# A change to a kernel

A Trainium2 kernel in raw Bass. Each change is traced through the code before it is run; then its result is given, and at the end why.

## The inputs

From the reference program:

~~~python
D_MODEL = 1024
BATCH = 1
SEQ = 512
DEPTH = 1
DEC_BATCH = 8
DEC_SEQ = 4
PAST_LEN = 4096
PAGE_SIZE = 128
D_RNN = D_MODEL
N_LRU_BLOCKS = 16
LRU_BLOCK = D_RNN // N_LRU_BLOCKS
LRU_CONV_W = 4
LRU_C = 8.0
D_CONV = D_MODEL
CONF_CONV_W = 31
N_EXPERTS = 16
N_GROUPS = 4
EXPERTS_PER_GROUP = N_EXPERTS // N_GROUPS
TOP_K = 2
D_EXPERT = D_MODEL // 2
N_IN = 2 * D_RNN + 2 * D_CONV + 2 * D_MODEL
SPLITS = [D_RNN, 2 * D_RNN, 2 * D_RNN + D_CONV, 2 * D_RNN + 2 * D_CONV, 2 * D_RNN + 2 * D_CONV + D_MODEL]
RMS_EPS = 1e-6
LN_EPS = 1e-5
kernel_name = 'hawk_conformer_moe_adaln_step'
~~~

The reference program's inputs, by name, type and shape:

~~~text
x_prompt: float32 [1, 512, 1024]
x_sample: float32 [8, 4, 1024]
state_lru_h: float32 [1, 8, 1024]
state_lru_conv: float32 [1, 8, 3, 1024]
state_conf_conv: float32 [1, 8, 30, 1024]
c_prompt: float32 [1, 1024]
c_sample: float32 [8, 1024]
w_ada: float32 [1, 1024, 6144]
b_ada: float32 [1, 6144]
g_mix: float32 [1, 1024]
g_ffn: float32 [1, 1024]
w_in: float32 [1, 1024, 6144]
b_in: float32 [1, 6144]
lru_conv_w: float32 [1, 4, 1024]
lru_conv_b: float32 [1, 1024]
lru_wa: float32 [1, 16, 64, 64]
lru_ba: float32 [1, 1024]
lru_wx: float32 [1, 16, 64, 64]
lru_bx: float32 [1, 1024]
lru_lambda: float32 [1, 1024]
w_lru_o: float32 [1, 1024, 1024]
conf_conv_w: float32 [1, 31, 1024]
conf_conv_b: float32 [1, 1024]
conf_ln_g: float32 [1, 1024]
conf_ln_b: float32 [1, 1024]
w_conf_o: float32 [1, 1024, 1024]
w_out: float32 [1, 1024, 1024]
w_router: float32 [1024, 16]
b_router: float32 [16]
w_gate: float32 [1, 16, 1024, 512]
w_up: float32 [1, 16, 1024, 512]
w_down: float32 [1, 16, 512, 1024]
g_final: float32 [1024]
~~~

## The kernel

This version passes the check below. Parts that the changes do not touch are left out, as marked.

~~~python
from contextlib import ExitStack
import concourse.bass as bass
from concourse import mybir
F32 = mybir.dt.float32
F32R = mybir.dt.float32r
BF16 = mybir.dt.bfloat16
I32 = mybir.dt.int32
ALU = mybir.AluOpType
ACT = mybir.ActivationFunctionType
AX = mybir.AxisListType.X
P = 128
D = 1024
# ... lines 13 to 21 left out
GC = 4
GW = GC * P
# ... lines 24 to 41 left out
G_U, G_GATE, G_CA, G_CB, G_BL, G_BC = 0, 2, 4, 6, 8, 10
def weight_stream():
    s = [("in", g) for g in (G_CA, G_CB, G_CA + 1, G_CB + 1, G_U, G_U + 1, G_GATE, G_GATE + 1)]
    s += [("in", G_BC), ("co", 0), ("in", G_BC + 1), ("co", 1)]
    s += [("in", G_BL), ("lo", 0), ("in", G_BL + 1), ("lo", 1)]
    return [(kind, g, c) for kind, g in s for c in range(2)]
def build(nc, a):
    stream = weight_stream()
    split_no, split_at = {}, []
    for n, (kind, g, c) in enumerate(stream):
        split_no[n] = len(split_at)
        split_at.append(n)
    HW = GW // 2
    PIECE = KC * HW
    with ExitStack() as ctx:
# ... lines 57 to 92 left out
        def carve(region, at, dims):
# ... lines 94 to 96 left out
            v = region[:, at:at + n]
# ... lines 98 to 104 left out
        ada_w = [[carve(x, at, (KC, 2 * P)) for x, at in two_of] for two_of in
# ... lines 106 to 126 left out
        tt = carve(region_b, 4352 + 2 * GC * T, (2, T))
        ii = carve(region_b, 4352 + 3 * GC * T - 2 * T, (2, T))
# ... lines 129 to 134 left out
        xc = carve(region_d, 4352, (GC, T))
        rec = carve(region_d, 6528, (2, T))
        xc_flat = [region_d[:, 4352 + 2 * h * T:4352 + 2 * (h + 1) * T] for h in range(2)]
        ii_flat, rec_flat = region_b[:, 4352 + 3 * GC * T - 2 * T:4352 + 3 * GC * T], region_d[:, 6528:6528 + 2 * T]
# ... lines 139 to 150 left out
        bg = [carve(region_e, m * T, (T,)) for m in range(GC - 1)] + [carve(region_d, 7616, (T,))]
# ... lines 152 to 185 left out
        hst = sb("hst", [P, 2, GC * NS])
# ... lines 187 to 198 left out
        mod_scr = nc.dram_tensor("mod_scr", (NSEQ, 6 * D), F32, kind="Internal").ap()
        hf_scr = nc.dram_tensor("hf_scr", (T, D), F32, kind="Internal").ap()
        acc_scr = nc.dram_tensor("acc_scr", (T + CAP, D), F32, kind="Internal").ap()
# ... lines 202 to 234 left out
        w_lo_ok = sem("w_lo_ok")
# ... lines 236 to 296 left out
        z_ok = sem("z_ok")
        last_tr = sem("last_tr")
# ... lines 299 to 348 left out
        ov_pe = sem("ov_pe")
        ov_dve = sem("ov_dve")
        ov_act = sem("ov_act")
        ov_st = sem("ov_st")
        ov_done = sem("ov_done")
        hot_ok = sem("hot_ok")
        row_lo_ok = sem("row_lo_ok")
        sum_ps = sem("sum_ps")
        fin_dve = sem("fin_dve")
        fin_act = sem("fin_act")
        gain_ok = sem("gain_ok")
        fin_rstd = sem("fin_rstd")
        fin_ok = sem("fin_ok")
        outs_done = sem("outs_done")
        last_out = sem("last_out")
        hrow_out = sem("hrow_out")
        y_out = [sem(f"y_out{s}") for s in range(2)]
        def cols(w, g):
            return w[0].rearrange("(k p) n -> p k n", p=P)[:, :, g * GW:(g + 1) * GW]
        source = {"in": a["w_in"], "co": a["w_conf_o"], "lo": a["w_lru_o"]}
        piece_of = {key_n: n for n, key_n in enumerate(stream)}
        x_p, x_s = a["x_prompt"][0], a["x_sample"].rearrange("s t d -> (s t) d")
        def x_rows(t):
            return x_s if t == NT - 1 else x_p[t * P:(t + 1) * P, :]
        work = []
        for g in (G_CA, G_CB, G_CA + 1, G_CB + 1, G_U, G_U + 1, G_GATE, G_GATE + 1):
            work += [("in", g, m) for m in range(GC)]
            if g == G_GATE + 1:
                work += [("mean", 0, 0)]
        for h, w in ((0, "co"), (1, "co"), (0, "lo"), (1, "lo")):
            g = (G_BC if w == "co" else G_BL) + h
            for m in range(GC):
                work += [("in", g, m)]
# ... lines 382 to 392 stand in the diff
        ada_after = {3 + c: c for c in range(2 * KC)}
        ada_done = 4 * KC
        units = []
        for e in range(NE + 1):
            if e < NE:
                units += [(w, e, c) for w in ("gate", "up") for c in range(2)]
            if e:
                units += [("down", e - 1, c) for c in range(2)]
        unit_no = {x: n for n, x in enumerate(units)}
        def hi_slot(n):
            return slot[n % SLOTS][:, 0, :]
        def lo_slot(n):
            return slot[n % SLOTS][:, 1, :]
        def raw_slot(n):
            return unit_raw[(n + 2) % RAWS]
        def last_use(n):
            kind, g, c = stream[n]
# ... lines 410 to 416 stand in the diff
            return ps[:, bank(n):bank(n) + 2, 0:HALF]
        def drained(eng, n):
            if n < 0:
                return
            if by_act[n]:
                eng.wait_ge(pair_act, sum(by_act[:n + 1]))
            else:
                eng.wait_ge(pair_dve, n + 1 - sum(by_act[:n + 1]))
        def two(v):
            return v.rearrange("p (h t) -> p h t", h=2)
        def seqs(v):
            return v.rearrange("p (s t) -> p s t", s=NS)
        def sum_banks(t):
            first = (2, 5, 0)[t % 3]
            return [first, first + 1], ps[0:TILES[t], first:first + 2, :]
        def x_bank(t):
            return (0, 2, 4, 0, 2)[t]
        class Chain:
            def __init__(self, eng, s):
                self.eng, self.s, self.n = eng, s, 0
            def do(self, ins):
                ins.then_inc(self.s, 1)
                self.n += 1
                return ins
            def wait(self):
                self.eng.wait_ge(self.s, self.n)
            def wait_but_one(self):
                self.eng.wait_ge(self.s, self.n - 1)
            def link(self, ins):
                self.do(ins)
                self.wait()
        LAST_DMAS = (1 + NS) + (1 + NS)
        block = ctx.enter_context(nc.Block())
        @block.sync
        def _(sp):
            def load(n):
                kind, g, c = stream[n]
                if n >= 2:
                    sp.wait_ge(w_lo_ok, n - 1)
                sp.dma_start(raw[n % 2], source[kind][0].rearrange("(k p) n -> p k n", p=P)
# ... lines 457 to 474 left out
            load_ada(0)
            load_ada(1)
            load_ada(2)
            load(1)
            sp.wait_ge(ada_k, KC)
            sp.wait_ge(x_tr, 2)
            load_ada(3)
            load(2)
            sp.wait_ge(zeroed, 5)
            for r in (1, 2):
                load_bias(r)
            sp.wait_ge(ada_k, 3 * KC)
            sp.dma_start(glu_s, a["conv_states"].rearrange("p (k s t) -> p k s t", k=KC, s=NS)).then_inc(states_in, 16)
            load(3)
            for c in range(2):
                load_ada_more(c)
            for w, src in zip(gate_w, (a["lru_wa"], a["lru_wx"])):
                for b in range(2):
                    sp.dma_start(w[64 * b:64 * b + 64, :, 64 * b:64 * b + 64],
                                 src[0].rearrange("(c b) i j -> b i c j", b=2)[b]).then_inc(bd_in, 16)
            sp.dma_start(wr[:, :, :], a["w_router"].rearrange("(p k) n -> p k n", p=P)).then_inc(bd_in, 16)
            sp.dma_start(br[:, :], a["b_router"].rearrange("(o n) -> o n", o=1).to_broadcast([P, NE]))\
              .then_inc(bd_in, 16)
            for i in range(1, KC):
                if i >= 2:
                    load(2 + i)
                sp.dma_start(acc_scr[(i - 1) * 96:i * 96, :], zero_row[0:96, :]).then_inc(y_clear, 16)
                load_ada_more(2 * i)
                load_ada_more(2 * i + 1)
            sp.dma_start(a["ccs"][0, :, 0:W30 - TS, :], a["state_conf_conv"][0, :, TS:W30, :])\
              .then_inc(outs_done, 16)
            def store_mod(r):
                sp.wait_ge(ada_ok, r)
                for j in range(4):
                    sp.dma_start(mod_scr[:, r * CH + j * GW:r * CH + (j + 1) * GW], mod_r[r][CT * j:CT * j + NSEQ, :])\
                      .then_inc(mod_store, 16)
            rows_at = piece_of[("in", G_BL, 1)] + 1
            for n in range(10, rows_at):
                load(n)
                if n == 11:
                    store_mod(1)
                if n == 13:
                    store_mod(2)
            sp.wait_ge(last_sb, 1)
            sp.dma_start(a["ccp"][0, 0], last_glu[0:W30, :]).then_inc(last_out, 16)
            for s in range(NS):
                sp.dma_start(a["ccs"][0, s, W30 - TS:, :], last_glu[W30 + TS * s:W30 + TS * (s + 1), :])\
                  .then_inc(last_out, 16)
            sp.wait_ge(last_sb, 2)
            sp.dma_start(a["lcp"][0, 0], last_u[0:W3, :]).then_inc(last_out, 16)
            for s in range(NS):
                r = W3 + TS * (s + 1)
                sp.dma_start(a["lcs"][0, s], last_u[r - W3:r, :]).then_inc(last_out, 16)
            for n in range(rows_at, len(stream)):
                load(n)
            sp.wait_ge(mod_store, 16 * 8)
            def spread(dst, j, done):
                src = mod_scr[:, j * D:(j + 1) * D]
                sp.dma_start(dst[:, 0, :], src[0:1, :].to_broadcast([P, D])).then_inc(done, 16)
                sp.dma_start(dst[0:TSAMP, 1, :], src[1:NSEQ, :].unsqueeze(1).to_broadcast([NS, TS, D]))\
                  .then_inc(done, 16)
            sp.wait_ge(last_out, 16 * LAST_DMAS)
            sp.wait_ge(z_ok, 4)
            spread(sh2_bc, 3, bc_in)
            sp.wait_ge(z_lo_ok, 2)
            sp.dma_start(wo[0], cols(a["w_out"], 0)).then_inc(wo_full[0], 16)
            sp.wait_ge(w_lo_ok, len(split_at))
            sp.dma_start(wo[1], cols(a["w_out"], 1)).then_inc(wo_full[1], 16)
            sp.wait_ge(pairs, place[("in", G_BL + 1, GC - 1)] + 1)
            spread(gt1_bc, 2, bc_in)
            spread(g2_bc, 4, bc_in)
            sp.wait_ge(last_sb, 3)
            sp.dma_start(a["hp"][0], last_h[0:1, :]).then_inc(hrow_out, 16)
            sp.dma_start(a["hs"][0], last_h[TS:TS * NS + 1:TS, :]).then_inc(hrow_out, 16)
            sp.wait_ge(pairs, len(work))
# ... lines 550 to 603 left out
        def _(pool):
            g = nc.gpsimd
            ch = Chain(pool, pool_step)
            ch.do(g.memset(ident[:, :], 0.0))
            ch.do(g.memset(tri[:, :], 0.0))
            ch.wait()
# ... lines 610 to 641 left out
            def gate_glu(k):
                n = place[("in", G_CB + k // GC, k % GC)]
                pool.wait_ge(pair_act, sum(by_act[:n + 1]))
                g.tensor_tensor(glu[:, k, W30:], glu[:, k, W30:], sg[:, k % 2, :], ALU.mult).then_inc(conv_ok, 1)
            def split_lo(q):
                pool.wait_ge(w_hi_ok, q + 1)
                g.tensor_tensor(w_lo[:, q % 2], raw[split_at[q] % 2], w_hi[:, q % 2].bitcast(F32), ALU.subtract)\
                 .then_inc(w_lo_ok, 1)
# ... lines 650 to 676 left out
            gate_glu(1)
            split_lo(4)
            gate_glu(2)
            split_lo(5)
            gate_glu(3)
            products(1)
            split_lo(6)
            products(2)
            split_lo(7)
            gate_glu(4)
            split_lo(8)
            gate_glu(5)
            products(3)
            gate_glu(6)
            split_lo(9)
            gate_glu(7)
            pool.wait_ge(y_clear, 16 * (KC - 1))
            g.memset(u[:, :, 0:W3], 0.0).then_inc(us_ok, 1)
            products(4)
            for k in range(1, 4):
                add_block(k)
            split_lo(10)
            split_lo(11)
            products(5)
            add_block(4)
            split_lo(12)
            split_lo(13)
            products(6)
            add_block(5)
            split_lo(14)
            split_lo(15)
            products(7)
            add_block(6)
            split_lo(16)
# ... lines 711 to 718 stand in the diff
                pool.wait_ge(hf_dve, t + 1)
                if t == 0:
                    pool.wait_ge(bc_in, 16 * 6)
                if t < NT - 1:
                    hk = hf[0:n, t % 2, :].rearrange("p (k q) -> p k q", k=KC)
                    g.tensor_tensor(hk, hk, sh2_bc[0:n, t // 4, :].rearrange("p (q k) -> p k q", k=KC), ALU.add)\
                     .then_inc(hf_sum, 1)
                pool.wait_ge(hf_sum, t + 1)
                g.dma_start(hf_scr[t * P:t * P + n, :], hf[0:n, t % 2, :]).then_inc(hf_store[t % 2], 16)
            pool.wait_ge(hf_store[0], 16 * 3)
            pool.wait_ge(hf_store[1], 16 * 2)
            def gather(e, s):
                g.indirect_dma_start(out=xg[s], out_offset=None, in_=hf_scr,
                                     in_offset=bass.IndirectOffsetOnAxis(ap=idx_i[:, e:e + 1], axis=0),
                                     bounds_check=T - 1, oob_is_err=False)\
                 .then_inc(xg_full[s], 16)
            def store(e, s):
                if e:
                    pool.wait_ge(y_store[1 - s], 16 * ((e + 1) // 2))
                g.indirect_dma_start(out=acc_scr, out_offset=bass.IndirectOffsetOnAxis(ap=idx_i[:, e:e + 1], axis=0),
                                     in_=yb[0:CAP, s, :], in_offset=None, bounds_check=T - 1, oob_is_err=False,
                                     compute_op=ALU.add).then_inc(y_store[s], 16)
            pool.wait_ge(lg_ps, NT)
            g.tensor_copy(tok6[:, :, :, 0:2], tokid[:, :, :].unsqueeze(2).to_broadcast([P, NT, NE, 2])).then_inc(tok_ok, 1)
            ch.link(g.iota(tok_tmp, pattern=[[1, T]], base=0, channel_multiplier=0))
            g.tensor_copy(iota_tok, tok_tmp).then_inc(tok_ok, 1)
            for e in range(NE - 2 + XGS):
                if e < NE:
                    if e >= XGS:
                        pool.wait_ge(xgt_ps, e - XGS + 1)
                    pool.wait_ge(idx_ok, e + 1)
                    gather(e, e % XGS)
                if e >= XGS:
                    pool.wait_ge(y_act, e - XGS + 1)
# ... lines 753 to 784 left out
        def _(act):
# ... lines 786 to 800 left out
            act.wait_ge(rms_ask, 1)
            s_.activation(nt1[:, :], ssq[:, :], ACT.Sqrt).then_inc(rms_sqrt, 1)
            act.wait_ge(rstd_ok, 1)
            def xt_copy(t):
                act.wait_ge(x_tr, t + 1)
                s_.activation(hm[:, :, t * P:t * P + TILES[t]],
                              ps[:, x_bank(t):x_bank(t) + 2, :].rearrange("p b (k c) -> p (b k) c", c=P)
                              [:, :, 0:TILES[t]], ACT.Copy).then_inc(xt_act, 1)
            def split_hi(q):
                n = split_at[q]
                act.wait_ge(raw_full[n % 2], 16 * (n // 2 + 1))
                if q >= 2:
                    act.wait_ge(pairs, last_use(split_at[q - 2]) + 1)
                s_.activation(w_hi[:, q % 2], raw[n % 2], ACT.Copy).then_inc(w_hi_ok, 1)
            xt_copy(0)
            split_hi(0)
            xt_copy(2)
            xt_copy(4)
            act.wait_ge(xt_dve, 2)
            act.wait_ge(xt_act, 3)
            for b in range(4):
                act.wait_ge(modt_ok, b + 1)
                k = 2 * b + 1
                s_.activation(hm[:, k, 0:TP], hm[:, k, 0:TP], ACT.Identity, bias=modt[:, k, 0:1],
                              scale=amod[:, k, 0:1]).then_inc(hm_odd, 1)
                act.wait_ge(samples_ok, b + 1)
                act.wait_ge(hm_even, b + 1)
                s_.activation(hm_hi[:, k - 1, :], hm[:, k - 1, :], ACT.Copy).then_inc(hm_hi_ok, 1)
                act.wait_ge(hm_odd, b + 1)
                s_.activation(hm_hi[:, k, :], hm[:, k, :], ACT.Copy).then_inc(hm_hi_ok, 1)
                if b == 2:
                    split_hi(1)
            act.wait_ge(sp_ask, 1)
# ... lines 834 to 839 stand in the diff
                    bias = rt[:, k, R_BIN + g // 2:R_BIN + g // 2 + 1]
                    if g in (G_CA, G_CA + 1):
                        ins = s_.activation(two(glu[:, k, W30:]), pair(n), ACT.Identity, bias=bias)
                    elif g in (G_CB, G_CB + 1):
                        if k >= 2:
                            act.wait_ge(conv_ok, k - 1)
                        ins = s_.activation(two(sg[:, k % 2, :]), pair(n), ACT.Sigmoid, bias=bias)
                    elif g in (G_U, G_U + 1):
                        if k == 0:
                            act.wait_ge(y_clear, 16 * (KC - 1))
                        ins = s_.activation(two(u[:, k, W3:]), pair(n), ACT.Identity, bias=bias)
                    elif g in (G_GATE, G_GATE + 1):
                        ins = s_.activation(two(z[:, k, :]), pair(n), ACT.Gelu_apprx_tanh, bias=bias)
                    else:
                        if m == 0 and g == G_BL + 1:
                            act.wait_ge(merged_ok, GC)
                        elif m == 0 and g != G_BC:
                            act.wait_ge(pair_dve, GC if g == G_BC + 1 else 2 * GC)
# ... lines 858 to 866 stand in the diff
                    ins = s_.activation(two(ii[:, m % 2, :]), pair(n), ACT.Sigmoid, bias=rt[:, k, R_BX:R_BX + 1])
                elif kind == "mean":
                    ins = s_.activation(two(ln_mean), pair(n), ACT.Copy, scale=1.0 / D)
                elif kind == "var":
                    ins = s_.activation(two(ln_rstd), pair(n), ACT.Sqrt, bias=eps_ln[:, :], scale=1.0 / D)
                ins.then_inc(pair_act, 1)
            def squares():
                act.wait_ge(last_tr, 1)
                for k in range(KC):
                    act.wait_ge(cent_ok, k // GC + 1)
                    s_.activation(ln_sq[:, k, :], dc[:, k, :], ACT.Square).then_inc(sq_ok, 1)
            def first_taps(k):
                act.wait_ge(conv_ok, k + 1)
                act.wait_ge(conv_new, 1)
                if k >= 2:
                    act.wait_ge(dc_ok, k - 1)
                taps = rt[:, k, R_CW:R_CW + 2]
                ins = s_.activation(dc[:, k, 0:TP], glu[:, k, 0:TP], ACT.Identity, bias=rt[:, k, R_CB:R_CB + 1],
                                    scale=taps[:, 0:1])
                if k < KC - 1:
                    ins = s_.activation(odd[k], glu[:, k, 1:1 + TP], ACT.Copy, scale=taps[:, 1:2])
                ins.then_inc(tap_ok, 1)
            taps_after = {6: 1, 8: 2, 10: 3, 13: 4, 17: 5, 20: 6, 22: 7}
            def decay(p):
                act.wait_ge(sp_ok, 1)
                act.wait_ge(pair_act, sum(by_act[:place[("i", p // 2, 2 * (p % 2) + 1)] + 1]))
                for c in range(2):
                    s_.activation(rec[:, c, :], tt[:, c, :], ACT.Exp, scale=sp8n[:, 2 * p + c:2 * p + c + 1])
                for c in range(2):
                    ins = s_.activation(tt[:, c, :], tt[:, c, :], ACT.Tanh, scale=sp4[:, 2 * p + c:2 * p + c + 1])
                ins.then_inc(t_ok, 1)
                act.wait_ge(fall_ok, p + 1)
                s_.activation(tt, tt, ACT.Sqrt).then_inc(sqrt_ok, 1)
                xp = xc[:, 2 * (p % 2):2 * (p % 2) + 2, :]
                s_.activation(xp, xp, ACT.Identity, bias=ones[:, 0:1], scale=-1.0).then_inc(decay_ok, 1)
            act.wait_ge(consts, 4)
            for n in range(len(work)):
                if not by_act[n]:
                    for q in split_after.get(n, ()):
                        split_hi(q)
                    continue
                kind, g, m = work[n]
                if (kind, g, m) == ("in", G_BC, 0):
                    squares()
                if (kind, g, m) == ("in", G_BC, 3):
                    for k in range(KC + 1):
                        if k < KC:
                            act.wait_ge(ln_ok, k + 1)
                            s_.activation(dc[:, k, :], dc[:, k, :], ACT.Silu, bias=rt[:, k, R_LNB:R_LNB + 1],
                                          scale=rt[:, k, R_LNG:R_LNG + 1]).then_inc(sn_ok, 1)
                        if k:
                            act.wait_ge(sn_ok, k)
                            s_.activation(dc_hi[:, k - 1, :], dc[:, k - 1, :], ACT.Copy).then_inc(dc_hi_ok, 1)
                drain(n)
                for q in split_after.get(n, ()):
# ... lines 922 to 928 stand in the diff
                        hs = slice(h * GC, (h + 1) * GC)
                        s_.activation(z_hi[:, hs], z[:, hs], ACT.Copy).then_inc(z_hi_ok, 1)
                if (kind, g, m) == ("in", G_BC, 3):
                    decay(0)
                if kind == "i" and m % 2 and (g, m) != (0, 1):
                    decay(2 * g + m // 2)
            def unit_high(n):
                act.wait_ge(unit_full[(n + 2) % RAWS], 16 * (n // RAWS + 1))
                if n >= SLOTS:
                    act.wait_ge(unit_used, n - SLOTS + 1)
                elif n >= 2:
                    act.wait_ge(out_ps, 2 * NT)
                s_.activation(hi_slot(n), raw_slot(n), ACT.Copy).then_inc(unit_hi, 1)
            def hft_half(t):
                n = TILES[t]
                act.wait_ge(hft_tr, t + 1)
                if t >= 2:
                    act.wait_ge(lg_ps, t - 1)
                s_.activation(hft[:, t % 2, 4:KC, 0:n],
                              ps[:, 5, :].rearrange("p (k c) -> p k c", k=4)[:, :, 0:n], ACT.Copy).then_inc(hft_act, 1)
            for t in range(NT):
                n = TILES[t]
                act.wait_ge(x1_ok, t + 1)
                if t:
                    act.wait_ge(ssq_ok, NT + t)
                s_.activation(yb[0:n, 1, :], x1[0:n, t, :], ACT.Square, accum_out=ssq[0:n, t:t + 1]).then_inc(ssq_ok, 1)
                if t:
                    hft_half(t - 1)
                act.wait_ge(rms_ask, t + 2)
                s_.activation(nt1[0:n, t:t + 1], ssq[0:n, t:t + 1], ACT.Sqrt).then_inc(rms_sqrt, 1)
                if t in (2, 3):
                    unit_high(t - 2)
            s_.activation(spt[:, 1, 0:1], eps_ln[:, :], ACT.Exp)
# ... lines 962 to 1010 left out
            s_.activation(xgt_hi[:, 0:GC, :], ps[:, 4, :].rearrange("p (k c) -> p k c", k=DE // P), ACT.Copy)\
# ... lines 1012 to 1049 left out
        def _(pe):
# ... lines 1051 to 1085 left out
            def first_part(n, k0, k1):
                kind, g, m = work[n]
                q = split_no[piece_of[(kind, g, m // 2)]]
                pe.wait_ge(w_lo_ok, q + 1)
                for k in range(k0, k1):
# ... lines 1091 to 1122 left out
            def chunk_split(n, q, m, x_hi, x_lo):
                for k in range(KC):
                    if x_hi is z_hi and k % GC == 0:
                        pe.wait_ge(z_lo_ok, k // GC + 1)
# ... lines 1127 to 1135 left out
            def rows_out(src, cols0, n, done):
                for k in range(KC):
                    ins = tr(ps[0:n, 4 + k // 4, (k % 4) * P:(k % 4 + 1) * P], src[:, k, cols0:cols0 + n], ident[:, :])
                ins.then_inc(last_tr, 1)
            for n, (kind, g, m) in enumerate(work):
                if n < 3:
                    continue
                if kind in ("in", "co", "lo"):
                    f = piece_of[(kind, g, m // 2)]
                    pe.wait_ge(w_lo_ok, split_no[f] + 1)
                    drained(pe, n - 2)
                    if kind == "in":
                        ins = chunk_split(n, split_no[f], m % 2, hm_hi, hm_lo)
                    elif kind == "lo":
# ... lines 1150 to 1153 left out
                elif kind in ("r", "i"):
                    drained(pe, n - 2)
                    pe.wait_ge(xc_ok, g * GC + m + 1)
                    for h in range(2):
                        ins = mm(ps[:, bank(n) + h, 0:HALF], gate_w[kind == "i"][:, g * GC + m, :],
                                 xc[:, m, h * HALF:(h + 1) * HALF], start=True, stop=True)
                    ins.then_inc(pairs, 1)
                elif kind == "mean":
# ... lines 1162 to 1168 left out
                elif kind == "var":
# ... lines 1170 to 1177 left out
                if (kind, g, m) == ("in", G_U, GC - 1):
# ... lines 1179 to 1183 left out
                if (kind, g, m) == ("lo", 0, 0):
                    pe.wait_ge(last_sb, 2)
                    rows_out(hlast, 0, 33, 2)
            drained(pe, len(work) - 1)
            drained(pe, len(work) - 2)
# ... lines 1189 to 1276 left out
            def gate_up(e):
                pe.wait_ge(xgt_act, e + 1)
                pe.wait_ge(xgt_dve, e + 1)
                for b, kind in enumerate(("gate", "up")):
                    for c in range(2):
                        n = unit_no[(kind, e, c)]
# ... lines 1283 to 1296 left out
            def down_half(e, c, hi, lo, first):
# ... lines 1298 to 1301 left out
                for k in range(2):
                    for x, w in ((hi, w_h), (lo, w_h), (hi, w_l)):
# ... lines 1304 to 1390 left out
        def _(dve):
# ... lines 1392 to 1397 left out
            def newton(n, lo, hi):
                r, q, w = rstd[0:n, lo:hi], nt1[0:n, lo:hi], ssq[0:n, lo:hi]
# ... lines 1400 to 1425 left out
            def modulation(b):
# ... lines 1427 to 1433 left out
                ch.do(v.tensor_tensor(modt[:, ks, :], turned[:, 0:2, 0:NSEQ], row(R_BSH), ALU.add))
# ... lines 1435 to 1437 left out
            for b in range(4):
# ... lines 1439 to 1445 left out
                ch.do(v.tensor_tensor(samples, samples, per_step(amod[:, ks, 1:]), ALU.mult))
                hm_scale(2 * b)
                ch.wait()
# ... lines 1449 to 1470 left out
            def conformer(k):
                dve.wait_ge(conv_ok, k + 1)
                acc = (dc[:, k, 0:TP], odd[k])
                if k == 0:
                    ch.do(v.tensor_scalar(acc[0], glu[:, k, 0:TP], rt[:, k, R_CW:R_CW + 1], rt[:, k, R_CB:R_CB + 1],
                                          ALU.mult, ALU.add))
                if k in (0, KC - 1):
                    ch.do(v.tensor_scalar(acc[1], glu[:, k, 1:1 + TP], rt[:, k, R_CW + 1:R_CW + 2], None, ALU.mult))
# ... lines 1479 to 1481 left out
                for j in range(2, 31):
                    ch.wait_but_one()
                    ch.do(v.scalar_tensor_tensor(acc[0] if j == 30 else sums[j % 2], glu[:, k, j:j + TP],
                                                 rt[:, k, R_CW + j:R_CW + j + 1],
                                                 acc[j % 2] if j < 4 else sums[j % 2], ALU.mult, ALU.add))
                ch.wait()
                ch.do(v.tensor_tensor(acc[0], acc[0], sums[1], ALU.add))
# ... lines 1489 to 1493 left out
            def lru_bias(k):
                m = k % GC
                n = place[("in", G_U + k // GC, k % GC)]
                dve.wait_ge(pair_act, sum(by_act[:n + 1]))
                dve.wait_ge(us_ok, KC + 1)
                ch.do(v.tensor_copy(u_s[:, k, :, W3:], seqs(u[:, k, W3 + TP:])))
                ch.link(v.tensor_scalar(xc[:, m, 0:TP], u[:, k, 0:TP], rt[:, k, R_LW:R_LW + 1], rt[:, k, R_LB:R_LB + 1],
                                        ALU.mult, ALU.add))
                ch.do(v.tensor_scalar(seqs(xc[:, m, TP:]), u_s[:, k, :, 0:TS], rt[:, k, R_LW:R_LW + 1],
                                      rt[:, k, R_LB:R_LB + 1], ALU.mult, ALU.add))
            def lru_tap(k, j):
                acc, acs = xc[:, k % GC, 0:TP], seqs(xc[:, k % GC, TP:])
                w = rt[:, k, R_LW + j:R_LW + j + 1]
                ch.wait()
                ch.do(v.scalar_tensor_tensor(acc, u[:, k, j:j + TP], w, acc, ALU.mult, ALU.add))
                ins = v.scalar_tensor_tensor(acs, u_s[:, k, :, j:j + TS], w, acs, ALU.mult, ALU.add)
                if j < 3:
                    ch.do(ins)
                else:
                    ins.then_inc(xc_ok, 1)
            def lru_conv(k):
                lru_bias(k)
                for j in range(1, 4):
                    lru_tap(k, j)
            def first_step(x):
                return x[:, :, TP:].rearrange("p m (s t) -> p m s t", s=NS)[:, :, :, 0]
            def lru_pair(p):
                return xc[:, 2 * (p % 2):2 * (p % 2) + 2, :]
            def lru_1(p):
                last = place[("i", p // 2, 2 * (p % 2) + 1)]
                dve.wait_ge(pair_act, sum(by_act[:last + 1]))
                ch.link(v.tensor_tensor(ii, ii, lru_pair(p), ALU.mult))
            def lru_2(p):
                dve.wait_ge(t_ok, p + 1)
                v.scalar_tensor_tensor(lru_pair(p), rec, 1.0, tt, ALU.add, ALU.mult).then_inc(fall_ok, 1)
            def lru_3(p):
                dve.wait_ge(sqrt_ok, p + 1)
                ch.link(v.scalar_tensor_tensor(tt, rec, 1.0, tt, ALU.add, ALU.mult))
                ch.link(v.memset(tt[:, :, 0:1], 1.0))
                ch.link(v.tensor_tensor(ii, ii, tt, ALU.mult))
                dve.wait_ge(decay_ok, p + 1)
                xp = lru_pair(p)
                before = hst[:, 0, 0:2 * NS].rearrange("p (m s) -> p m s", m=2)
# ... lines 1537 to 1543 stand in the diff
                gate = place[("in", G_GATE + p // 2, 2 * (p % 2) + 1)]
                dve.wait_ge(pair_act, sum(by_act[:gate + 1]))
                zz = z[:, 2 * p:2 * p + 2, :]
                v.tensor_tensor(zz, zz, rec, ALU.mult).then_inc(z_ok, 1)
            def last_rows(i, n, bank_rows):
                dve.wait_ge(last_tr, i + 1)
                dst = (last_glu, last_u, last_h)[i]
                if i == 2:
                    dve.wait_ge(z_ok, 4)
                for h in range(2):
                    ins = v.tensor_copy(dst[0:n, h * 512:(h + 1) * 512], ps[0:n, 4 + h, :])
                ins.then_inc(last_sb, 1)
            dve.wait_ge(conv_new, 1)
            for k in range(KC):
                conformer(k)
                if k in (1, 4):
                    mod_finish(1 + k // 4)
            def w_low(q):
                dve.wait_ge(w_lo_ok, q)
                dve.wait_ge(w_hi_ok, q + 1)
                v.tensor_tensor(w_lo[:, q % 2], raw[split_at[q] % 2], w_hi[:, q % 2].bitcast(F32), ALU.subtract)\
                 .then_inc(w_lo_ok, 1)
            n = place[("mean", 0, 0)]
            dve.wait_ge(pair_act, sum(by_act[:n + 1]))
            for h in range(2):
                hs = slice(h * GC, (h + 1) * GC)
                v.tensor_tensor(dc[:, hs], dc[:, hs], ln_mean.unsqueeze(1).to_broadcast([P, GC, T]), ALU.subtract)\
                 .then_inc(cent_ok, 1)
            last_rows(0, 62, 0)
            w_low(17)
            dve.wait_ge(sq_ok, KC)
            ch.link(v.tensor_tensor(ln_sq[:, 0:4], ln_sq[:, 0:4], ln_sq[:, 4:8], ALU.add))
            ch.link(v.tensor_tensor(ln_sq[:, 0:2], ln_sq[:, 0:2], ln_sq[:, 2:4], ALU.add))
            v.tensor_tensor(ln_sq[:, 0], ln_sq[:, 0], ln_sq[:, 1], ALU.add).then_inc(sq_summed, 1)
            dve.wait_ge(mod_store, 16 * 8)
            for k in range(2):
                lru_conv(k)
            n = place[("var", 0, 0)]
            dve.wait_ge(pair_act, sum(by_act[:n + 1]))
            ch.link(v.reciprocal(ln_rstd, ln_rstd))
            for k in range(KC):
                v.tensor_tensor(dc[:, k, :], dc[:, k, :], ln_rstd, ALU.mult).then_inc(ln_ok, 1)
            for k in range(KC):
# ... lines 1587 to 1596 stand in the diff
                dve.wait_ge(pairs, n + 1)
                act_n = place[("in", (G_BC if w == "co" else G_BL) + h, m)]
                dve.wait_ge(pair_act, sum(by_act[:act_n + 1]))
                if w == "co":
                    if k == 0:
                        dve.wait_ge(last_tr, 2)
                    v.tensor_tensor(two(merged[:, k, :]), pair(n), two(bg[m]), ALU.mult).then_inc(pair_dve, 1)
                else:
# ... lines 1605 to 1651 stand in the diff
                if h == 0:
                    last_rows(2, 33, 2)
            dve.wait_ge(x1_in, 16 * NT)
            dve.wait_ge(bc_in, 16 * 6)
            dve.wait_ge(hrow_out, 32)
            dve.wait_ge(last_out, 16 * LAST_DMAS)
            def unit_low(n):
                dve.wait_ge(unit_hi, n + 1)
                v.tensor_tensor(lo_slot(n), raw_slot(n), hi_slot(n).bitcast(F32), ALU.subtract).then_inc(unit_lo, 1)
            def residual_samples():
                dve.wait_ge(out_ps, 2 * NT)
                tmp, xs = yb[0:TSAMP, 0, :], x1[0:TSAMP, NT - 1, :]
                for j in range(4):
                    ch.do(v.tensor_copy(tmp[:, j * 2 * P:(j + 1) * 2 * P], ps[TSAMP * j:TSAMP * (j + 1), 0, 0:2 * P]))
                ch.wait()
                ch.link(v.tensor_tensor(tmp, tmp, gt1_bc[0:TSAMP, 1, :], ALU.mult))
                v.tensor_tensor(xs, xs, tmp, ALU.add).then_inc(x1_ok, 1)
                dve.wait_ge(x1_ok, NT)
            def residual(t):
                if t == NT - 1:
                    residual_samples()
                    return
                n = TILES[t]
                for h in range(2):
                    j = 2 * t + h
                    dve.wait_ge(out_ps, j + 1)
                    tmp = yb[0:n, 0, h * 512:(h + 1) * 512]
                    v.tensor_tensor(tmp, ps[0:n, j % 4, :], gt1_bc[0:n, t // 4, h * 512:(h + 1) * 512], ALU.mult)\
                     .then_inc(x1_half, 1)
                    dve.wait_ge(x1_half, j + 1)
                    xh = x1[0:n, t, h * 512:(h + 1) * 512]
                    ins = v.tensor_tensor(xh, xh, tmp, ALU.add)
                    if h == 0:
                        ch.link(ins)
# ... lines 1686 to 1731 left out
            ch.do(v.tensor_tensor(lg[:, 0:NT - 1, :], ps[:, 6, 0:(NT - 1) * NE].rearrange("p (t e) -> p t e", e=NE),
                                  br[:, :].unsqueeze(1).to_broadcast([P, NT - 1, NE]), ALU.add))
            ch.do(v.tensor_tensor(lg[0:TSAMP, NT - 1, :], ps[0:TSAMP, 6, (NT - 1) * NE:NT * NE], br[0:TSAMP, :], ALU.add))
            ch.wait()
# ... lines 1736 to 1746 left out
            ch.do(v.tensor_tensor(sums2[:, :, 0:3], quad[:, :, 1:4], by(0, 3), ALU.add))
            ch.do(v.tensor_tensor(sums2[:, :, 3:5], quad[:, :, 2:4], by(1, 2), ALU.add))
            ch.do(v.tensor_tensor(sums2[:, :, 5:6], quad[:, :, 3:4], by(2, 1), ALU.add))
            ch.do(v.tensor_tensor(beats[:, :, 0, 0:3], quad[:, :, 1:4], by(0, 3), ALU.is_gt))
            ch.do(v.tensor_tensor(beats[:, :, 1, 0:1], quad[:, :, 0:1], by(1, 1), ALU.is_ge))
            ch.do(v.tensor_tensor(beats[:, :, 1, 1:3], quad[:, :, 2:4], by(1, 2), ALU.is_gt))
            ch.do(v.tensor_tensor(beats[:, :, 2, 0:2], quad[:, :, 0:2], by(2, 2), ALU.is_ge))
            ch.do(v.tensor_tensor(beats[:, :, 2, 2:3], quad[:, :, 3:4], by(2, 1), ALU.is_gt))
            ch.do(v.tensor_tensor(beats[:, :, 3, 0:3], quad[:, :, 0:3], by(3, 3), ALU.is_ge))
            ch.wait()
            h1, gs = gsb[:, 0], gsb[:, 1]
            ch.do(v.tensor_reduce(gs.rearrange("p t g -> p (t g)"), sums2, AX, ALU.max))
            ch.do(v.tensor_reduce(rank.rearrange("p t (g e) -> p (t g) e", e=EG), beats, AX, ALU.add))
# ... lines 1760 to 1771 left out
            ch.do(v.tensor_tensor(key, ps[:, 7, 0:NT * NE].rearrange("p (t e) -> p t e", t=NT), selb[:, :, :], ALU.mult))
# ... lines 1773 to 1847 left out
            for j in range(MORE):
                ch.do(v.tensor_scalar(ovf[:, :, j], cnt[:, :], float(CAP * (j + 1)), None, ALU.is_gt))
            ch.wait()
# ... lines 1851 to 1882 left out
            v.tensor_tensor(xgt_lo[:, 0:GC, :], ps[:, 4, :].rearrange("p (k c) -> p k c", k=DE // P),
                            xgt_hi[:, 0:GC, :].bitcast(F32), ALU.subtract).then_inc(ht_lo_ok, 1)
# ... lines 1885 to 1927 left out
            for t in range(NT + 1):
                if t < NT:
# ... lines 1930 to 1932 left out
                    ch.do(v.tensor_tensor(sum_banks(t)[1], sum_banks(t)[1],
# ... lines 1934 to 1939 left out
                if t < NT:
                    ch.wait()
# ... lines 1942 to 1954 left out
def kernel(**inputs):
# ... lines 1956 to 1960 left out
    for name in _INS:
        x = _np.ascontiguousarray(inputs[name])
        arrays[f"in_{name}"] = x
        aps[name] = nc.dram_tensor(f"in_{name}", x.shape, mybir.dt.from_np(x.dtype), kind="ExternalInput").ap()
    for name, shape in _OUTS:
        aps[name] = nc.dram_tensor(f"out_{name}", shape, F32, kind="ExternalOutput").ap()
    def feed(name, x):
        arrays[f"in_{name}"] = x = _np.ascontiguousarray(x)
        aps[name] = nc.dram_tensor(f"in_{name}", x.shape, mybir.dt.from_np(x.dtype), kind="ExternalInput").ap()
# ... lines 1970 to 1978 left out
~~~

## The check

Each version is built for the chip and then run in the instruction-level simulator with its race detector on. The run must end, and the outputs must be finite and agree with the reference within bounds. A version can fail by a data race, a semaphore race, a deadlock, NaN or inf, wrong values, a read of memory that it has not written, or a refusal by the build. The simulator fills memory that was never written with NaN and refuses most reads of bytes that still belong to an earlier tile.

## Change 1, to the kernel above

~~~diff
--- before.py
+++ after.py
@@ -382,11 +382,12 @@
                 if (h, w, m) == (0, "co", 2):
                     work += [("var", 0, 0)]
                     work += [(x, 0, c) for c in range(2) for x in ("r", "i")]
-                if (h, w, m) == (1, "co", 2):
-                    work += [(x, 1, c) for c in range(2) for x in ("r", "i")]
+                if (h, w) == (1, "co") and m in (0, GC - 1):
+                    k0 = 2 if m == 0 else GC
+                    work += [(x, k // GC, k % GC) for k in (k0, k0 + 1) for x in ("r", "i")]
             for m in range(GC):
                 work += [(w, h, m)]
-                if (h, w, m) in ((0, "co", GC - 1), (1, "co", 0)):
+                if (h, w, m) == (1, "co", 2):
                     work += [(x, h, c) for c in range(2, GC) for x in ("r", "i")]
         by_act = [w[0] not in ("co", "lo") for w in work]
         place = {w: n for n, w in enumerate(work)}
@@ -410,7 +411,10 @@
             return place[(kind, g, 2 * c + 1)]
         split_after = {}
         for q in range(2, len(split_at)):
-            split_after.setdefault(last_use(split_at[q - 2]), []).append(q)
+            at = last_use(split_at[q - 2])
+            if work[at + 1][0] == "r" and work[at][0] == "in":
+                at += 4
+            split_after.setdefault(at, []).append(q)
         def bank(n):
             return 4 if n == 2 else 2 * (n % 2)
         def pair(n):
@@ -711,8 +715,8 @@
             add_block(KC - 1)
             pool.wait_ge(xc_ok, 2)
             split_lo(18)
-            pool.wait_ge(w_lo_ok, 24)
-            for q in range(24, len(split_at)):
+            pool.wait_ge(w_lo_ok, 27)
+            for q in range(27, len(split_at)):
                 split_lo(q)
             for t in range(NT):
                 n = TILES[t]
@@ -834,6 +838,10 @@
             s_.activation(spt[:, 1, :], spt[:, 0, :], ACT.Exp, scale=-1.0).then_inc(sp_exp, 1)
             def drain(n):
                 kind, g, m = work[n]
+                if kind == "r":
+                    act.wait_ge(last_tr, 1)
+                    if (g * GC + m) % 2 == 0 and g + m:
+                        act.wait_ge(z_ok, (g * GC + m) // 2)
                 act.wait_ge(pairs, n + 1)
                 if kind == "in":
                     k = (g % 2) * GC + m
@@ -858,9 +866,6 @@
                         ins = s_.activation(two(bg[m]), pair(n), ACT.Sigmoid, bias=bias)
                 elif kind == "r":
                     k = g * GC + m
-                    act.wait_ge(last_tr, 1)
-                    if k % 2 == 0 and k:
-                        act.wait_ge(z_ok, k // 2)
                     ins = s_.activation(two(tt[:, m % 2, :]), pair(n), ACT.Sigmoid, bias=rt[:, k, R_BA:R_BA + 1])
                 elif kind == "i":
                     k = g * GC + m
@@ -922,7 +927,7 @@
                     split_hi(q)
                 if n in taps_after:
                     first_taps(taps_after[n])
-                if (kind, g, m) == ("in", G_BL, 1):
+                if (kind, g, m) == ("in", G_BL, 0):
                     act.wait_ge(pairs, place[("co", 1, GC - 1)] + 1)
                     for h in range(2):
                         act.wait_ge(z_ok, 2 * h + 2)
@@ -1537,7 +1542,9 @@
                 ch.link(v.tensor_tensor(before, first_step(xp), rt[:, 2 * p:2 * p + 2, R_H0:R_H0 + NS], ALU.mult))
                 ch.do(v.tensor_tensor(first_step(ii), first_step(ii), before, ALU.add))
                 ch.do(v.memset(first_step(xp), 0.0))
-                ch.link(v.memset(xp[:, :, 0:1], 0.0))
+                ch.do(v.memset(xp[:, :, 0:1], 0.0))
+            def lru_scan(p):
+                ch.wait()
                 ch.link(v.tensor_tensor_scan(rec_flat, xc_flat[p % 2], ii_flat, 0.0, ALU.mult, ALU.add))
             def lru_4(p):
                 ch.do(v.tensor_copy(hlast[:, 2 * p:2 * p + 2, :], rec[:, :, TP - 1:]))
@@ -1587,10 +1594,12 @@
                 dve.wait_ge(dc_hi_ok, k + 1)
                 v.tensor_tensor(dc_lo[:, k, :], dc[:, k, :], dc_hi[:, k, :].bitcast(F32), ALU.subtract)\
                  .then_inc(dc_lo_ok, 1)
-                if k % 4:
-                    lru_tap(2 + k // 4, k % 4)
-                else:
-                    lru_bias(2 + k // 4)
+                if k in (1, 3):
+                    lru_bias(2 + k // 2)
+                if k == 5:
+                    lru_tap(2, 1)
+            lru_tap(2, 2)
+            lru_tap(2, 3)
             def gated(w, h, m):
                 n = place[(w, h, m)]
                 k = h * GC + m
@@ -1605,47 +1614,57 @@
                     v.tensor_tensor(two(bg[m]), pair(n), two(bg[m]), ALU.mult).then_inc(pair_dve, 1)
                     drained(dve, n)
                     v.tensor_tensor(merged[:, k, :], merged[:, k, :], bg[m], ALU.add).then_inc(merged_ok, 1)
+            gated("co", 0, 0)
             w_low(19)
             lru_1(0)
-            gated("co", 0, 0)
+            lru_tap(3, 1)
             lru_2(0)
+            lru_tap(3, 2)
+            lru_tap(3, 3)
             gated("co", 0, 1)
             lru_3(0)
             gated("co", 0, 2)
+            w_low(20)
+            lru_scan(0)
             lru_4(0)
-            w_low(20)
             gated("co", 0, 3)
             dve.wait_ge(z_ok, 1)
             lru_conv(4)
+            lru_conv(5)
             lru_1(1)
-            lru_conv(5)
+            w_low(21)
             lru_2(1)
-            w_low(21)
             lru_3(1)
+            lru_scan(1)
             lru_4(1)
+            w_low(22)
             dve.wait_ge(z_ok, 2)
             for k in range(6, KC):
                 lru_conv(k)
             lru_1(2)
+            w_low(23)
+            gated("co", 1, 0)
             lru_2(2)
-            w_low(22)
             lru_3(2)
+            lru_scan(2)
+            gated("co", 1, 1)
             lru_4(2)
-            gated("co", 1, 0)
-            w_low(23)
+            w_low(24)
+            gated("co", 1, 2)
             lru_1(3)
             lru_2(3)
-            gated("co", 1, 1)
+            gated("co", 1, 3)
             lru_3(3)
+            lru_scan(3)
             lru_4(3)
+            w_low(25)
             dve.wait_ge(z_ok, 4)
-            last_rows(1, 35, 1)
-            gated("co", 1, 2)
-            gated("co", 1, 3)
             for h in range(2):
                 dve.wait_ge(z_hi_ok, h + 1)
                 hs = slice(h * GC, (h + 1) * GC)
                 v.tensor_tensor(z_lo[:, hs], z[:, hs], z_hi[:, hs].bitcast(F32), ALU.subtract).then_inc(z_lo_ok, 1)
+            w_low(26)
+            last_rows(1, 35, 1)
             for h in range(2):
                 for m in range(GC):
                     gated("lo", h, m)
~~~

### Trace

1. Hunks, in order.
- 382: moves the "r"/"i" entries of `work` within the "co" half (`place`, `by_act`, `pair` banks 0 to 3).
- 410: shifts some `split_after` positions by 4.
- 711: Pool resumes `split_lo` at 27 instead of 24 (`w_lo_ok`).
- 834/858: the `last_tr` and `z_ok` waits of "r" go ahead of the `pairs` wait.
- 922: the `z_hi` copies move to after `("in", G_BL, 0)`.
- 1537: the scan leaves `lru_3` for `lru_scan`.
- 1587: the taps of blocks 2 and 3 are spread differently (`xc`).
- 1605: DVE is reordered. It takes `w_low(24)` to `w_low(26)`, and `last_rows(1, 35, 1)` moves behind `w_low(26)`.

2. The new `work`. Eight groups give 0 to 31, and mean is 32. in10,0..2 are 33 to 35, var 36, r00 i00 r01 i01 37 to 40, in10,3 41. co0 is 42 to 45. in11,0 is 46, r02 to i03 47 to 50, in11,1..3 51 to 53, r10 to i11 54 to 57. co1,0..2 are 58 to 60, r12 to i13 61 to 64, co1,3 65. in8 is 66 to 69, lo0 70 to 73, in9 74 to 77, lo1 78 to 81. Every (kind, g, m) occurs once, so `place` is complete.

3. `split_after`. The pieces in `stream` are: BC 16,17; co0 18,19; BC+1 20,21; co1 22,23; BL 24,25; lo0 26,27; BL+1 28,29; lo1 30,31. The positions are q=18 at 34, 19 at 41, 20 at 43, 21 at 45, 22 at 51, 24 at 59, 25 at 65, 26 at 67 and 31 at 77. For q=23, at=53 and `work[54][0]` is "r", so it becomes 57. Can `work[at + 1]` run off the end? The largest at is 77 of 82, so it cannot. A later position is harmless to `w_hi`, because `split_hi` still waits for `pairs`.

4. Who makes each low half? Pool stops after 18, and DVE takes 19 to 26. Pool's `pool.wait_ge(w_lo_ok, 27)` then admits 27 to 31. DVE's `dve.wait_ge(w_lo_ok, q)` keeps the count serial, so 27 means pieces 0 to 26. No wait can be met by the wrong increment here.

5. Early DVE order. `gated("co", 0, 0)` precedes `w_low(19)`. Could PE need piece 19 first? co0,0 uses piece 18, which Pool makes after `xc_ok` 2, so `pairs` 43 arrives. `w_low(20)` follows co0,2, and `split_hi(20)` stands at 43, after `decay(0)`. `decay(0)` needs `fall_ok` 1 from `lru_2(0)`, which is issued earlier. This part moves on.

6. `lru_scan(0)` runs after `w_low(20)`. Its `ch.wait()` covers both memsets of `xp`, which are now unlinked, before the scan reads `xc_flat`. The two memsets target different columns (first steps after TP, and column 0). `lru_tap` for block 2 waits on the chain each time, and `xc_ok` rises for block 2 before block 3. `lru_bias(2)` and `lru_bias(3)` write `xc` slots 2 and 3, which have no earlier tenant among the `xc` blocks.

7. Middle trip. r02 drains after `z_ok` 1, which `lru_4(0)` gives. `lru_conv(4)` rewrites slot 0 after `dve.wait_ge(z_ok, 1)`. `w_low(21)` (position 45) comes after `lru_1(1)`, which needs i03 at 50; that needs only xc blocks 2 and 3. `w_low(22)` needs ACT past 51, where in11,1 uses piece 20. `lru_1(2)` needs i11 at 57, and in11,2 and in11,3 use piece 21, already made. `w_low(23)` has its split at 57. co1,0 uses piece 22.

8. Late trip. `w_low(24)` has its split at 59, and co1,1 there needs `drained` of 57, which is by ACT. r12's `z_ok` 3 comes from `lru_4(2)`, ahead of `w_low(24)`. `gated("co", 1, 2)` frees co1,2's bank before `lru_1(3)` needs i12 and i13. co1,3 uses piece 23, so `gated("co", 1, 3)` is met. `w_low(25)` has its split at 65; raw piece 25 is loaded by the loop `for n in range(10, rows_at)`. The `z_hi` copies at 66 wait for `z_ok` 4, which `lru_4(3)` gives before DVE waits for `z_hi_ok`. DVE therefore reaches `w_low(26)`.

9. What does `w_low(26)` need? `dve.wait_ge(w_hi_ok, q + 1)` is 27, so `split_hi(26)` must have run. That starts with `act.wait_ge(raw_full[n % 2], 16 * (n // 2 + 1))`, which is `raw_full[0]` at 224, the fourteenth even piece. So `load(26)` must have been issued on the sync queue.

10. Where does `load(26)` stand? `rows_at = piece_of[("in", G_BL, 1)] + 1` is 25 + 1 = 26. The first loop therefore issues 10 to 25. Then come `sp.wait_ge(last_sb, 1)`, the `last_out` stores, and `sp.wait_ge(last_sb, 2)`. Only after those does `for n in range(rows_at, len(stream))` issue 26. Is there another loader of 26? The earlier printed calls are `load(1)` to `load(3)` and `load(2 + i)` for i up to 7, that is up to 9. Lines 457 to 474 are left out, but they sit at the start of the sync block, and `raw` has two slots.

11. Who makes `last_sb` 2? `last_rows` increments it once per call: call 0 gives 1, call 1 gives 2. Call 1 now stands directly after `w_low(26)` on the same DVE stream, and call 2 is later still. The cycle closes: DVE waits for `w_hi_ok` 27, ACT waits for `raw_full[0]` 224, sync waits for `last_sb` 2, and that increment sits behind DVE's wait. Before the change, DVE's last `w_low` was 23, Pool took 24 onward, and `last_rows(1, 35, 1)` depended on no piece above 25.

12. Could anything else release it? PE's `rows_out` at lo0,0 also waits for `last_sb` 2 and gives only `last_tr`. Pool stands at `w_lo_ok` 27, which needs the blocked `w_low(26)`. No printed line frees any of the four waits.

13. PSUM: the rows of u stay in banks 4 and 5 until the late `last_rows(1)`, while `pair` for n > 2 uses 0 to 3. The next writer, `rows_out` for the h rows, waits for `last_sb` 2. No collision shows there.

14. Weighing. The reordered `work`, the scan split and the waits close without a race in the printed lines. The cycle of steps 9 to 11 depends on no timing and is met on every schedule. The forecast is a deadlock, with DVE held at `w_low(26)`, ACT at `split_hi(26)` and sync at `last_sb` 2.

Verdict before the run: it deadlocks (chance of passing: 3 in 100).

### Result

The version deadlocked.

~~~text
DeadlockException: Deadlock detected!
simulate(): machine quiescent with 8 timeline(s) still parked — deadlock:
  Core 0: ACT waits for SP, SP waits for DVE, DVE waits for ACT.
  The program has branches, so an instruction said to be still to come may never run.
  Core 0: ACT is stuck at I-1384 (EventSemaphore, just before kernel.py:818): raw_full0 (Sem100) is 208 and must be >= 224. SP I-221 (DMACopy, kernel.py:460) would add 16, but comes 9 instructions after I-211, where SP is stuck; 2 more instructions would add to it.
  Core 0: SP is stuck at I-211 (DMACopy, kernel.py:528): last_sb (Sem177) is 1 and must be >= 2. DVE I-8891 (TensorCopy, kernel.py:1561) would add 1, but comes 2 instructions after I-8888, where DVE is stuck; 1 more instruction would add to it.
  Core 0: DVE is stuck at I-8888 (TensorTensor, kernel.py:1571): w_hi_ok (Sem102) is 26 and must be >= 27. ACT I-1385 (Activation, kernel.py:818) would add 1, but comes 1 instruction after I-1384, where ACT is stuck; 5 more instructions would add to it.
  Core 0: PL is stuck at I-736 (EventSemaphore, just before kernel.py:652): w_lo_ok (Sem103) is 26 and must be >= 27. DVE I-8888 (TensorTensor, kernel.py:1571) would add 1, but DVE is stuck at it; 5 more instructions would add to it.
  Core 0: PE is stuck at I-5029 (EventSemaphore, just before kernel.py:1137): w_lo_ok (Sem103) is 26 and must be >= 27. PL I-737 (TensorTensor, kernel.py:652) would add 1, but comes 1 instruction after I-736, where PL is stuck; 5 more instructions would add to it.
~~~

## Trying a fix

Steps 9 to 11 found this fault: DVE I-8888 is `w_low(26)` with `w_hi_ok` 26 of 27, ACT I-1384 needs `raw_full0` 224, SP I-211 needs `last_sb` 2. The repair must put `last_rows(1, 35, 1)` ahead of `w_low(26)`, yet behind `z_ok` 4, because PE's `rows_out(hlast, ...)` relies on `last_sb` 2.

~~~diff
--- before.py
+++ after.py
@@ -1660,4 +1660,5 @@
             w_low(25)
             dve.wait_ge(z_ok, 4)
+            last_rows(1, 35, 1)
             for h in range(2):
                 dve.wait_ge(z_hi_ok, h + 1)
@@ -1665,5 +1666,4 @@
                 v.tensor_tensor(z_lo[:, hs], z[:, hs], z_hi[:, hs].bitcast(F32), ALU.subtract).then_inc(z_lo_ok, 1)
             w_low(26)
-            last_rows(1, 35, 1)
             for h in range(2):
                 for m in range(GC):
~~~

`gated("co", 0, 0)` has already waited for `last_tr` 2, so `last_rows(1, 35, 1)` can run and release SP. `load(26)` then needs only `w_lo_ok` 25, which `w_low(24)` gives. DVE still makes pieces 19 to 26 and Pool 27 to 31. The place after `z_ok` 4 and before the `z_lo` loop is that of the kernel before the change. The remaining risk is a race in the reordered scans or in left-out overlays that the deadlock hid. Chance of passing: 88 in 100.

The patched version passed the check.

The run confirms that the cycle is gone. The patch cures it by withdrawing the one move that placed `last_rows` behind `w_low(26)`; the rest of the change stays. The try's "must" is too strong. By the printed lines, `last_rows` directly after the `z_lo` loop, or `load(26)` issued ahead of `sp.wait_ge(last_sb, 2)`, would also break this cycle. That `rows_out(hlast, ...)` "relies on" `last_sb` 2 for its data is not shown: `chunk_split` waits for `z_lo_ok`, likely ordering `hlast` too (the `lo` call is left out). The wait does guard PSUM: `rows_out` writes banks 4 and 5, which `last_rows(1, 35, 1)` must have read first. The patched version was not run on a chip.

## Why change 1 failed

An increment must not stand, on its own queue, behind work whose input is loaded only after a wait for that increment. Before the change, `last_rows(1, 35, 1)` stood behind no late piece, since Pool made the low halves of those pieces. The rule comes from the code and the message. The Trainium skill's page on debugging hangs names unsatisfiable semaphore waits as a cause of hangs, so a chip would hang too (not run).

The trace in hindsight. The forecast was right, by the real cause. Steps 9 to 11 decided it, and the message bears them out.

Step 7's "needs only xc blocks 2 and 3" is too strong: PE first works in11,0 at 46, which uses piece 20, and ACT also waits for `pair_dve` 4 there and for `z_ok` 1 at r02. All of these come earlier on DVE than `lru_1(1)`, so the order it checks still holds.

Step 6's "no earlier tenant" counts only the `xc` blocks; what else used those bytes rests on carve lines partly left out. Step 10 leaned on the position of left-out sync lines, and step 13 on PE lines not printed. The message settles step 10, since the next `raw_full0` increment comes from a load still ahead of SP. The patched version shows no fault under this checker in the lines of step 6. It also reads the rows of u earlier than step 13 assumed, so its pass does not test the late read described there. That settles nothing about the chip.

To carry over. When work that consumes a streamed piece moves ahead of an increment on one queue, find where the load of that piece is issued, and check that the load does not stand behind a wait for that same increment.
